# A change to a kernel

A Trainium2 kernel in Tile. Each change is traced through the code before it is run; then its result is given, and at the end why.

## The inputs

From the reference program:

~~~python
D_MODEL = 4096
BATCH = 1
SEQ = 256
DEPTH = 2
N_EVEN = (DEPTH + 1) // 2
N_ODD = DEPTH // 2
EPS = 1e-6
ROPE_THETA = 500000.0
HEAD_DIM = 128
ROT_DIM = HEAD_DIM // 4
S5_WIDTH = D_MODEL // 4
S5_GROUP = 16
S5_GROUPS = S5_WIDTH // S5_GROUP
S5_STATE = 64
DIL_PATTERNS = ((128, 1), (512, 4), (2048, 16))
N_DIL = len(DIL_PATTERNS)
DIL_HEADS = D_MODEL // 512
DIL_WIDTH = DIL_HEADS * HEAD_DIM
EVEN_IN = 2 * S5_WIDTH + 3 * N_DIL * DIL_WIDTH + DIL_WIDTH
EVEN_MIX = S5_WIDTH + DIL_WIDTH
MLA_HEADS = D_MODEL // HEAD_DIM
MLA_NOPE = HEAD_DIM - ROT_DIM
MLA_V = HEAD_DIM
Q_RANK = 1536
KV_RANK = 512
IDX_HEADS = D_MODEL // 128
IDX_DIM = 128
IDX_TOPK_MAX = 256
Q_BLOCK = 128
C_WIDTH = MLA_HEADS * MLA_V
ODD_IN = Q_RANK + KV_RANK + ROT_DIM + IDX_DIM + IDX_HEADS + C_WIDTH
kernel_name = 'hybrid_s5_dilated_dsa_trunk'
~~~

The reference program's inputs, by name, type and shape:

~~~text
x: float32 [1, 256, 4096]
even_norm: float32 [1, 4096]
even_w_in: float32 [1, 4096, 12288]
s5_lambda_re: float32 [1, 64, 64]
s5_lambda_im: float32 [1, 64, 64]
s5_log_step: float32 [1, 64]
s5_b_re: float32 [1, 64, 64, 16]
s5_b_im: float32 [1, 64, 64, 16]
s5_c_re: float32 [1, 64, 16, 64]
s5_c_im: float32 [1, 64, 16, 64]
s5_d: float32 [1, 1024]
s5_glu_w: float32 [1, 1024, 1024]
s5_glu_b: float32 [1, 1024]
even_w_out: float32 [1, 2048, 4096]
odd_norm: float32 [1, 4096]
odd_w_in: float32 [1, 4096, 6336]
mla_q_norm: float32 [1, 1536]
mla_kv_norm: float32 [1, 512]
idx_k_norm: float32 [1, 128]
mla_w_uq: float32 [1, 1536, 4096]
mla_w_uk: float32 [1, 512, 32, 96]
mla_w_uv: float32 [1, 512, 32, 128]
idx_w_q: float32 [1, 1536, 4096]
odd_w_out: float32 [1, 4096, 4096]
final_norm: float32 [4096]
~~~

## The kernel

This version passes the check below. Parts that the changes do not touch are left out, as marked.

~~~python
import math
import numpy as np
import concourse.bass as bass
import concourse.tile as tile
from concourse import mybir
F32 = mybir.dt.float32
F32R = mybir.dt.float32r
I32 = mybir.dt.int32
AF = mybir.ActivationFunctionType
OP = mybir.AluOpType
D = 4096
L = 256
EPS = 1e-6
# ... lines 14 to 47 left out
def _blocks(n):
    k = -(-n // 512)
    out, o = [], 0
    for i in range(k):
        w = min(-(-n // (k * 16)) * 16, n - o)
        out.append((o, w))
        o += w
    return out
def head_cols(h):
    c = []
    for g in range(3):
        for j in range(2):
            b = 2 * S5W + g * 3 * 1024 + j * 1024 + h * HD
            c.append(np.arange(b, b + HD))
    for g in range(3):
        b = 2 * S5W + g * 3 * 1024 + 2 * 1024 + h * HD
        c.append(np.arange(b, b + HD))
    b = 2 * S5W + 9 * 1024 + h * HD
    c.append(np.arange(b, b + HD))
    return np.concatenate(c)
def column_plan():
    plan = {}
    plan['even_in'] = ([np.arange(0, 1024)] + [head_cols(h) for h in range(NH_E)]
                       + [np.arange(1024, 2048)])
    cq = np.arange(0, QR)
    rest = np.arange(QR, QR + KVR + ROT + HD + NH)
    gate = np.arange(QR + KVR + ROT + HD + NH, 6336)
# ... lines 75 to 81 stand in the diff
    for g in range(8):
        c = []
        for h in range(4 * g, 4 * g + 4):
            c += [np.arange(h * HD + ROT, (h + 1) * HD), np.arange(h * HD, h * HD + ROT)]
        uq.append(np.concatenate(c))
    plan['uq'] = uq
    plan['uk'] = [np.arange(g * 384, (g + 1) * 384) for g in range(8)]
    plan['uv'] = [np.arange(g * 512, (g + 1) * 512) for g in range(8)]
    return plan
PER_STEP = {'uq': 2, 'uk': 2, 'uv': 2}
EVEN_OUT_K = list(range(8, 15)) + list(range(0, 8)) + [15]
def pack_weight(w, chunks, kper, korder=None):
    kt = w.shape[0] // 128
    korder = korder or list(range(kt))
    w3 = w.reshape(kt, 128, w.shape[1])
    out = []
    for cols in chunks:
        for s in range(0, kt, kper):
            blk = w3[korder[s:s + kper]][:, :, cols]
            out.append(blk.transpose(1, 0, 2).reshape(-1))
    return np.concatenate(out)
def lay_out(inp):
    f = {k: np.asarray(v) for k, v in inp.items()}
    a = {}
    x = f['x'][0]
    a['xtok'] = np.ascontiguousarray(x)
    a['xT'] = np.ascontiguousarray(x.T.reshape(8, 4, 128, L).transpose(0, 2, 1, 3).reshape(8, 128, 4 * L))
    plan = column_plan()
    a['w_even_in'] = pack_weight(f['even_w_in'][0], plan['even_in'], 1)
    a['w_glu'] = pack_weight(f['s5_glu_w'][0], plan['glu'], 1)
    a['w_even_out'] = pack_weight(f['even_w_out'][0], plan['even_out'], 1, EVEN_OUT_K)
    a['w_odd_in'] = pack_weight(f['odd_w_in'][0], plan['odd_in'], 1)
    a['w_iq'] = pack_weight(f['idx_w_q'][0], plan['iq'], 1)
# ... lines 115 to 121 stand in the diff
    put('ge', f['even_norm'][0].reshape(32, 128).T)
    put('go', f['odd_norm'][0].reshape(32, 128).T)
    put('gq', f['mla_q_norm'][0].reshape(12, 128).T)
    put('gkv', f['mla_kv_norm'][0].reshape(4, 128).T)
    def pairs(v):
        return v.reshape(NPAIR, 128).T
    put('lre', pairs(f['s5_lambda_re'][0]))
    put('lim', pairs(f['s5_lambda_im'][0]))
    put('lst', pairs(np.repeat(f['s5_log_step'][0][:, None], 64, 1)))
    put('sd', f['s5_d'][0].reshape(8, 128).T)
    put('nv', np.concatenate([np.arange(16), 16 * np.arange(16)]).astype(np.float32)[None])
    inv = (500000.0 ** (-np.arange(0, ROT, 2) / ROT)).astype(np.float32)
    ang = np.arange(L, dtype=np.float32)[:, None] * inv[None]
    c, s = np.cos(ang.astype(np.float64)).astype(np.float32), np.sin(ang.astype(np.float64)).astype(np.float32)
    rope = np.concatenate([c, c, -s, s], 1).reshape(2, 128, 64).transpose(1, 0, 2).reshape(128, 128)
    put('rope', rope)
    a['sp'] = sp
    i = np.arange(128)[:, None]
    j = np.arange(128)[None, :]
    mk = np.zeros((128, 3, 256), np.float32)
    for g, dil in enumerate((1, 4, 16)):
        same = (i - j) % dil == 0
        if g == 0:
            off = (i + 128 - j) <= 128
        else:
            off = same
        mk[:, g, :128] = np.where(off & same, 0.0, NEG)
        mk[:, g, 128:] = np.where((j <= i) & same, 0.0, NEG)
    a['mk'] = mk.reshape(128, 768)
    a['ident'] = np.eye(128, dtype=np.float32)
    def blockdiag(re, im):
        o = np.zeros((128, NPAIR, 2, 32), np.float32)
        for r, v in enumerate((re, im)):
# ... lines 155 to 158 left out
    a['bpad'] = np.ascontiguousarray(
# ... lines 160 to 163 left out
    a['gfin'] = f['final_norm'].reshape(1, D)
    return {k: np.ascontiguousarray(v) for k, v in a.items()}
SHAPES = {
    'xtok': (L, D), 'xT': (8, 128, 1024), 'w_even_in': (D * 12288,), 'w_glu': (1024 * 1024,),
    'w_even_out': (2048 * D,), 'w_odd_in': (D * 6336,), 'w_iq': (QR * D,), 'w_uq': (QR * D,),
    'w_uk': (KVR * 3072,), 'w_uv': (KVR * D,), 'w_odd_out': (D * D,), 'sp': (128, SPW),
    'mk': (128, 768), 'ident': (128, 128), 'bpad': (8, 128, 256), 'cpad': (128, 2048),
    'glub': (1, 1024), 'gkidx': (1, HD), 'gfin': (1, D),
}
class Chunk:
    def __init__(self, name, w, off, ks, kper, ncols, act, evac, req=None, begin=None):
# ... lines 175 to 180 stand in the diff
    def add(self, gen, rate=1.0, first=False):
        j = [gen, rate, 0.0, False]
        self.jobs.insert(0, j) if first else self.jobs.append(j)
        return j
    def step(self, j):
        if j[3]:
            return
        try:
# ... lines 189 to 192 left out
    def advance(self):
        for j in list(self.jobs):
# ... lines 195 to 198 left out
    def finish(self, j):
        while not j[3]:
            self.step(j)
def build(nc, t, debug=None, marks=None):
    with tile.TileContext(nc) as tc:
        _build(nc, tc, t, debug, marks)
def _build(nc, tc, t, debug, marks):
    from contextlib import ExitStack
    ctx = ExitStack()
    with ctx:
        cp = ctx.enter_context(tc.tile_pool(name="const", bufs=1))
        big = ctx.enter_context(tc.tile_pool(name="big", bufs=1))
        st = ctx.enter_context(tc.tile_pool(name="stream", bufs=1))
        ps = ctx.enter_context(tc.tile_pool(name="psum", bufs=1, space=bass.MemoryType.PSUM))
        dr = ctx.enter_context(tc.tile_pool(name="dram", bufs=1, space=bass.MemoryType.DRAM))
        ctx.enter_context(tc.manual_schedule())
        V, A, G, T, DMA = nc.vector, nc.scalar, nc.gpsimd, nc.tensor, nc.sync
        banks = [ps.tile([128, 512], F32, name=f"bank{i}") for i in range(8)]
        x2d = dr.tile([L, D], F32, name="x2d") if debug is None or 'x2' not in debug else debug['x2']
        gated = dr.tile([128, 2, D], F32, name="gated") if debug is None or 'gate' not in debug else debug['gate']
        main_set = list(range(6))
        side_set = [6, 7]
        rot = {'main': 0, 'side': 0}
        def side_bank():
            b = banks[side_set[rot['side'] % len(side_set)]]
# ... lines 224 to 227 left out
        mhalf = cp.tile([128, 2], F32, name="mhalf")
        rstd = cp.tile([128, 2], F32, name="rstd")
        ss = cp.tile([128, 2, 8], F32, name="ss")
        tmp2 = cp.tile([128, 4, 2], F32, name="tmp2")
# ... lines 232 to 235 left out
        steps = []
        side = Side()
        def add_chunk(c):
            n = len(c.ks) // c.kper
            for i in range(n):
                steps.append((c, i, i == 0, i == n - 1))
        raw, hl = {}, {}
        def dma(i):
            c, s, _, _ = steps[i]
            wd = c.kper * c.ncols
            r = st.tile([128, wd], F32, name="wr", tag="wr", bufs=3)
            o = c.off + s * 128 * wd
            DMA.dma_start(r, t[c.w][o:o + 128 * wd].rearrange("(p c) -> p c", p=128))
            raw[i] = r
        def split(i):
# ... lines 251 to 258 stand in the diff
        def matmul(i):
            c, s, first, last = steps[i]
            if first:
                nb = len(c.blocks)
# ... lines 263 to 287 stand in the diff
                V.tensor_tensor(lo, src, hi.bitcast(F32), op=OP.subtract)
            else:
                A.activation(hi, src, AF.Copy, scale=scale)
                V.scalar_tensor_tensor(lo, src, scale, hi.bitcast(F32), op0=OP.mult, op1=OP.subtract)
        def rsqrt(y, v):
            G.tensor_tensor(y, v, mhalf, op=OP.pow)
            a = tmp2[:, 3, :]
            G.tensor_tensor(a, y, y, op=OP.mult)
            G.tensor_tensor(a, a, v, op=OP.mult)
            G.tensor_scalar(a, a, -0.5, 1.5, op0=OP.mult, op1=OP.add)
            G.tensor_tensor(y, y, a, op=OP.mult)
        def total(v, sums):
            m = sums.shape[2]
            if m == 1:
                G.tensor_copy(v, sums[:, :, 0])
            else:
                G.tensor_tensor(v, sums[:, :, 0], sums[:, :, 1], op=OP.add)
                for k in range(2, m):
                    G.tensor_tensor(v, v, sums[:, :, k], op=OP.add)
        def rstd_of(y, sums, n):
            v = tmp2[:, 0, :]
            total(v, sums)
            G.tensor_scalar(v, v, 1.0 / n, EPS, op0=OP.mult, op1=OP.add)
            rsqrt(y, v)
        def factor_of(f, sums, n):
            v, r2 = tmp2[:, 1, :], tmp2[:, 2, :]
            total(v, sums)
            G.tensor_scalar(v, v, 1.0 / n, None, op0=OP.mult)
            G.tensor_tensor(r2, rstd, rstd, op=OP.mult)
            G.tensor_tensor(v, v, r2, op=OP.mult)
            G.tensor_scalar(v, v, EPS, None, op0=OP.add)
            rsqrt(f, v)
            G.tensor_tensor(f, f, rstd, op=OP.mult)
        def evac_scaled(c, dst, scale):
            k = 0
            for q in range(2):
                for b, (o, n) in enumerate(c.blocks):
                    src = c.banks[q][b][:, :n]
                    d = dst(q)[:, o:o + n]
                    if k % 2 == 0:
                        if scale is None:
                            A.activation(d, src, AF.Copy)
                        else:
                            A.activation(d, src, AF.Copy, scale=scale[:, q:q + 1])
                    else:
                        if scale is None:
                            V.tensor_copy(d, src)
                        else:
                            V.tensor_scalar(d, src, scale[:, q:q + 1], None, op0=OP.mult)
                    k += 1
        def rope_to(eng, v, m1, m2, tab_c, tab_s):
            eng.tensor_tensor(m1, v, tab_c, op=OP.mult)
            eng.tensor_tensor(m2[..., 0:16], v[..., 16:32], tab_s[..., 0:16], op=OP.mult)
            eng.tensor_tensor(m2[..., 16:32], v[..., 0:16], tab_s[..., 16:32], op=OP.mult)
            eng.tensor_tensor(v, m1, m2, op=OP.add)
        def rope_tabs(n):
            c = rope[:, :, None, 0:32].to_broadcast([128, 2, n, 32])
            s = rope[:, :, None, 32:64].to_broadcast([128, 2, n, 32])
            return c, s
        ep = ctx.enter_context(ExitStack())
        e = ep.enter_context(tc.tile_pool(name="even", bufs=1))
        xh = big.tile([128, 32, L], F32R, name="xh", tag="xh")
        xl = big.tile([128, 32, L], F32R, name="xl", tag="xl")
# ... lines 351 to 357 left out
        def x_dma(i, k0=0, k1=4):
            if k0 == 0:
                xpiece[i] = e.tile([128, 1024], F32, name="xp", tag="SP", bufs=2)
            DMA.dma_start(xpiece[i][:, k0 * L:k1 * L], t['xT'][i][:, k0 * L:k1 * L])
        def x_split(i, k0=0, k1=4):
            p = xpiece[i]
            for k in range(k0, k1):
                kt = 4 * i + k
# ... lines 366 to 372 stand in the diff
                DMA.dma_start(g, xt[:, :, i * 1024:(i + 1) * 1024])
                yield
                yield
                for q in range(2):
                    A.activation(g[:, q], g[:, q], AF.Square, accum_out=ss[:, q, i:i + 1])
                    yield
            rstd_of(rstd, ss[:, :, 0:4], D)
            yield
        s5 = {}
# ... lines 382 to 400 left out
        def bp_dma(b4):
            bp = e.tile([128, 4, 2, 32], F32, name="bp")
            DMA.dma_start(bp, t['bpad'][b4].rearrange("p (a r c) -> p a r c", a=4, r=2))
            bps[b4] = bp
        def s5_tables(b4):
# ... lines 406 to 409 left out
            kk, z = w['m2'][:, 0], w['m2'][:, 1]
# ... lines 411 to 461 left out
            tm = w['n2'][:, 0]
            crb = cr[:, :, None].to_broadcast([128, 4, 32])
            cib = ci[:, :, None].to_broadcast([128, 4, 32])
            G.tensor_tensor(bb[:, 0], bp[:, :, 0], crb, op=OP.mult)
            G.tensor_tensor(tm, bp[:, :, 1], cib, op=OP.mult)
            G.tensor_tensor(bb[:, 0], bb[:, 0], tm, op=OP.subtract)
            G.tensor_tensor(bb[:, 1], bp[:, :, 1], crb, op=OP.mult)
            G.tensor_tensor(tm, bp[:, :, 0], cib, op=OP.mult)
            G.tensor_tensor(bb[:, 1], bb[:, 1], tm, op=OP.add)
# ... lines 471 to 473 left out
            for r in range(2):
                T.transpose(bk[:, r * 128:(r + 1) * 128], bb[:, r].rearrange("p a c -> p (a c)"), ident)
            for j in range(4):
                rows = slice(32 * j, 32 * j + 32)
                A.activation(bt2[rows, b4 % 2, j], bk[rows, 0:256].rearrange("p (r s) -> p r s", r=2), AF.Copy)
            yield
        def s5_angle_table(p):
            ab = s5['ab', p // 4]
            q = p % 4
            tab = e.tile([128, 2, 16, 16], F32, name="tab", bufs=2)
            n2 = e.tile([128, 2, 16, 16], F32, name="n2", tag="n2")
            a2 = ab[:, :, q, 16:32]
            bc = ab[:, 0, q, 0:16]
            bs = ab[:, 1, q, 0:16]
            G.tensor_tensor(tab, a2[:, :, :, None].to_broadcast([128, 2, 16, 16]),
                            bc[:, None, None, :].to_broadcast([128, 2, 16, 16]), op=OP.mult)
            for r in range(2):
                G.tensor_tensor(n2[:, r], a2[:, 1 - r, :, None].to_broadcast([128, 16, 16]),
                                bs[:, None, :].to_broadcast([128, 16, 16]), op=OP.mult)
            G.tensor_tensor(tab[:, 0], tab[:, 0], n2[:, 0], op=OP.subtract)
# ... lines 494 to 499 stand in the diff
            DMA.dma_start(cpad, t['cpad'].rearrange("p (a r c) -> p a r c", a=NPAIR, r=2))
            dt, lr, mag = tiny("s5dt"), tiny("s5lr"), tiny("s5mag")
            ta, tb, a, b = tiny("s5ta"), tiny("s5tb"), tiny("s5a"), tiny("s5b")
            ki = e.tile([128, NPAIR], I32, name="s5ki")
            s5.update(lr=lr, mag=mag, ta=ta, tb=tb)
            pexp(dt, spc('lst'), a, b, ki)
            yield
            V.tensor_scalar(lr, spc('lre'), -1e-4, None, op0=OP.min)
            V.tensor_tensor(ta, lr, dt, op=OP.mult)
            pexp(mag, ta, a, b, ki)
            yield
            V.tensor_tensor(ta, spc('lim'), dt, op=OP.mult)
            V.tensor_scalar(b, ta, 1.0 / TWO_PI, RND, op0=OP.mult, op1=OP.add)
            V.tensor_scalar(b, b, -RND, None, op0=OP.add)
            V.scalar_tensor_tensor(ta, b, -C1, ta, op0=OP.mult, op1=OP.add)
            V.scalar_tensor_tensor(ta, b, -C2, ta, op0=OP.mult, op1=OP.add)
            V.tensor_scalar(a, ta, RND10, None, op0=OP.add)
            V.tensor_scalar(a, a, -RND10, None, op0=OP.add)
            V.tensor_tensor(tb, ta, a, op=OP.subtract)
            V.scalar_tensor_tensor(tb, b, -C3, tb, op0=OP.mult, op1=OP.add)
            V.tensor_copy(ta, a)
            V.tensor_scalar(cpad[:, :, 1], cpad[:, :, 1], -1.0, None, op0=OP.mult)
            yield
            for _ in s5_tables(0):
                yield
        def s5_main(stage):
            for i in range(4):
                bk = side_bank()
                for k in range(2):
                    ct = 2 * i + k
                    for q in range(2):
                        T.transpose(bk[:, k * L + q * 128:k * L + (q + 1) * 128],
                                    stage[:, q, ct * 128:(ct + 1) * 128], ident)
                A.activation(yT[:, 2 * i:2 * i + 2, :], bk.rearrange("p (k c) -> p k c", k=2), AF.Copy)
# ... lines 534 to 536 left out
            for b4 in range(8):
# ... lines 538 to 541 left out
                for j in range(4):
# ... lines 543 to 560 left out
                    mg = s5['mag'][:, p:p + 1].to_broadcast([128, L])
                    for r in range(2):
                        V.tensor_tensor_scan(sc[:, r], mg, m1[:, r], 0.0, op0=OP.mult, op1=OP.add)
                    sf = e.tile([128, 2, L], F32, name="sf", bufs=4)
# ... lines 565 to 569 left out
                    sfs.append(sf)
# ... lines 571 to 573 left out
                for r in range(2):
                    for j in range(4):
                        rows = slice(32 * j, 32 * j + 32)
                        T.matmul(bk[rows, :L], cpad[:, 4 * b4 + j, r, :], sfs[j][:, r, :], start=(r == 0), stop=(r == 1))
# ... lines 578 to 582 left out
                A.activation(g1, y, AF.Square)
                V.tensor_scalar(g1, g1, 0.044715, 1.0, op0=OP.mult, op1=OP.add)
                V.tensor_tensor(g1, g1, y, op=OP.mult)
                A.activation(g2, g1, AF.Tanh, scale=math.sqrt(2.0 / math.pi))
                V.scalar_tensor_tensor(y, g2, 1.0, y, op0=OP.add, op1=OP.mult)
                yield
            cur['yh'] = big.tile([128, 8, L], F32R, name="yh", tag="mha")
            cur['yl'] = big.tile([128, 8, L], F32R, name="yl", tag="mla")
            for k in range(0, 8, 2):
                split_to(cur['yh'][:, k:k + 2, :], cur['yl'][:, k:k + 2, :], yT[:, k:k + 2, :], 0.5)
                yield
        def even_head(h, stage):
            rr = e.tile([128, 2, 2, 6, 32], F32, name="rr", tag="n2")
            r1, r2 = rr[:, 0], rr[:, 1]
            zs = e.tile([128, 2, 128], F32, name="zs")
            mx = e.tile([128, 2, 3], F32, name="mx")
# ... lines 599 to 605 stand in the diff
            yield
            S = e.tile([128, 3, 384], F32, name="S", tag="SP", bufs=2)
            qk = {}
            def tr(g):
                bk = side_bank()
                for a in range(2):
                    for q in range(2):
                        T.transpose(bk[:, a * L + q * 128:a * L + (q + 1) * 128],
                                    stage[:, q, (2 * g + a) * 128:(2 * g + a + 1) * 128], ident)
                o = e.tile([128, 2, L], F32, name="qkT", bufs=2)
                A.activation(o, bk.rearrange("p (a c) -> p a c", a=2), AF.Copy)
                qk[g] = o
            def score(g):
                bk = side_bank()
                o = qk.pop(g)
                T.matmul(bk[:, 0:128], o[:, 0, 0:128], o[:, 1, 0:128], start=True, stop=True)
                T.matmul(bk[:, 128:384], o[:, 0, 128:256], o[:, 1, :], start=True, stop=True)
# ... lines 623 to 634 left out
            V.tensor_reduce(sm[:, 0], mx, op=OP.max, axis=mybir.AxisListType.X)
            V.tensor_scalar(sm[:, 0], sm[:, 0], -SCALE, None, op0=OP.mult)
            A.activation(S[:, :, 0:128], S[:, :, 0:128], AF.Exp, bias=sm[:, 0, 0:1], scale=SCALE,
                         accum_out=sm[:, 1, 0:1])
            A.activation(S[:, :, 128:384], S[:, :, 128:384], AF.Exp, bias=sm[:, 0, 1:2], scale=SCALE,
                         accum_out=sm[:, 1, 1:2])
# ... lines 641 to 652 left out
            for g in range(3):
                T.matmul(bk[:, 0:128], PT[:, g, 0:128], stage[:, 0, 768 + g * 128:896 + g * 128],
                         start=(g == 0), stop=(g == 2))
            for g in range(3):
                for a in range(2):
                    T.matmul(bk[:, 128:256], PT[:, g, 128 + a * 128:256 + a * 128],
# ... lines 659 to 666 left out
            for q in range(2):
                T.transpose(bk[:, q * 128:(q + 1) * 128], ob[:, q], ident)
            split_to(mhb[:, h, :], mlb[:, h, :], bk[:, :L])
            yield
        cur = {}
        def act_x(k):
            return xh[:, k, :], xl[:, k, :]
        woff = 0
        def req_u(k):
            while cur['xdone'] < k // 4:
                side.step(cur['x'])
        def x_gen():
            cur['xdone'] = 0
            for i in range(1, 8):
                if i + 1 < 8:
                    x_dma(i + 1)
                x_split(i, 0, 2)
                yield
                x_split(i, 2, 4)
                cur['xdone'] = i
# ... lines 687 to 694 stand in the diff
            side.finish(s5['prep'])
            stage = e.tile([128, 2, 1024], F32, name="ustage", tag="A")
            evac_scaled(c, lambda q: stage[:, q], rstd)
            s5['job'] = side.add(s5_main(stage), 0.55)
        add_chunk(Chunk('u', 'w_even_in', 0, list(range(32)), 1, 1024, act_x, evac_u, req=req_u, begin=begin_u))
        woff = D * 1024
        def evac_head(h):
            def f(c):
                if h > 0:
                    side.finish(cur['head'])
                stage = e.tile([128, 2, 1280], F32, name="hstage", tag="A")
                evac_scaled(c, lambda q: stage[:, q], rstd)
                cur['head'] = side.add(even_head(h, stage), 0.65, first=True)
            return f
        for h in range(NH_E):
            add_chunk(Chunk(f'h{h}', 'w_even_in', woff, list(range(32)), 1, 1280, act_x, evac_head(h)))
            woff += D * 1280
        def evac_z(c):
            side.finish(cur['head'])
            side.finish(s5['job'])
            z = e.tile([128, 2, 1024], F32, name="z", tag="A")
            evac_scaled(c, lambda q: z[:, q], rstd)
            cur['z'] = z
            def silu():
                for q in range(2):
                    for b in range(2):
                        zz = z[:, q, b * 512:(b + 1) * 512]
                        th = e.tile([128, 512], F32, name="zt", tag="tab", bufs=2)
                        A.activation(th, zz, AF.Tanh, scale=0.5)
                        V.scalar_tensor_tensor(zz, th, 1.0, zz, op0=OP.add, op1=OP.mult)
                        yield
            cur['zj'] = side.add(silu(), 1.0)
        add_chunk(Chunk('z', 'w_even_in', woff, list(range(32)), 1, 1024, act_x, evac_z))
        def begin_glu():
            gb = e.tile([128, 1024], F32, name="gb", tag="SP", bufs=2)
            DMA.dma_start(gb, t['glub'].to_broadcast([128, 1024]))
            cur['gb'] = gb
        def evac_glu(c):
            side.finish(cur['zj'])
            z, gb = cur['z'], cur['gb']
            for q in range(2):
                for b in range(2):
                    src = c.banks[q][b]
                    th = e.tile([128, 512], F32, name="gt", tag="tab", bufs=2)
                    V.tensor_tensor(th, src, gb[:, b * 512:(b + 1) * 512], op=OP.add)
                    A.activation(th, th, AF.Tanh, scale=0.5)
                    zz = z[:, q, b * 512:(b + 1) * 512]
                    V.scalar_tensor_tensor(zz, th, 1.0, zz, op0=OP.add, op1=OP.mult)
            mha = big.tile([128, 8, L], F32R, name="mha", tag="mha")
            mla = big.tile([128, 8, L], F32R, name="mla", tag="mla")
# ... lines 745 to 750 stand in the diff
                    bk = side_bank()
                    for k in range(2):
                        ct = 2 * i + k
                        for q in range(2):
                            T.transpose(bk[:, k * L + q * 128:k * L + (q + 1) * 128],
                                        z[:, q, ct * 128:(ct + 1) * 128], ident)
                    tm = e.tile([128, 2, L], F32, name="am", tag="m1")
                    V.scalar_tensor_tensor(tm, bk.rearrange("p (k c) -> p k c", k=2), 0.125,
                                           yT[:, 2 * i:2 * i + 2, :], op0=OP.mult, op1=OP.mult)
                    split_to(mha[:, 2 * i:2 * i + 2, :], mla[:, 2 * i:2 * i + 2, :], tm)
                    cur['adone'] = 2 * i + 2
                    yield
            cur['aj'] = side.add(aout(), 1.0)
        add_chunk(Chunk('glu', 'w_glu', 0, list(range(8)), 1, 1024,
                        lambda k: (cur['yh'][:, k, :], cur['yl'][:, k, :]), evac_glu, begin=begin_glu))
        x2h, x2l = {}, {}
        def act_mix(k):
            if k < 8:
                return cur['mha'][:, k, :], cur['mla'][:, k, :]
            return mhb[:, k - 8, :], mlb[:, k - 8, :]
        def req_mix(k):
            if k < 8:
                while cur['adone'] <= k or (k == 7 and not cur['aj'][3]):
                    side.step(cur['aj'])
        xres = {}
        def req_eo(i):
            def f(k):
                req_mix(k)
                if k == (7 if i == 0 else 9):
                    r = e.tile([128, 2, 1024], F32, name="x2s", tag="AB"[i % 2])
                    DMA.dma_start(r, t['xtok'].rearrange("(t p) c -> p t c", p=128)[:, :, i * 1024:(i + 1) * 1024])
                    xres[i] = r
            return f
        def evac_eo(i):
            def f(c):
                if i >= 2:
                    side.finish(cur['x2j', i - 2])
                if i == 0:
                    cur['x2h'] = big.tile([128, 32, L], F32R, name="x2h", tag="xh")
                    cur['x2l'] = big.tile([128, 32, L], F32R, name="x2l", tag="xl")
# ... lines 791 to 797 left out
                def g():
                    for q in range(2):
                        sq = e.tile([128, 1024], F32, name="sq", tag="SP", bufs=2)
                        A.activation(sq, r[:, q], AF.Square, accum_out=ss[:, q, i:i + 1])
                    yield
                    for u in range(4):
                        bk = side_bank()
                        for k in range(2):
                            ct = 2 * u + k
                            for q in range(2):
                                T.transpose(bk[:, k * L + q * 128:k * L + (q + 1) * 128],
                                            r[:, q, ct * 128:(ct + 1) * 128], ident)
                        for k in range(2):
                            kt = 8 * i + 2 * u + k
                            split_to(cur['x2h'][:, kt, :], cur['x2l'][:, kt, :], bk[:, k * L:(k + 1) * L], spc('go', kt))
                        cur['x2done'] = 8 * i + 2 * u + 2
                        yield
                    if i == 3:
                        rstd_of(rstd, ss[:, :, 0:4], D)
                        yield
                cur['x2j', i] = side.add(g(), 0.5)
            return f
        for i in range(4):
            add_chunk(Chunk(f'eo{i}', 'w_even_out', i * 2048 * 1024, EVEN_OUT_K, 1, 1024, act_mix, evac_eo(i),
                            req=req_eo(i)))
# ... lines 823 to 832 left out
            o = od['stack'].enter_context(tc.tile_pool(name="odd", bufs=1))
# ... lines 834 to 869 left out
            def g():
                for q in range(2):
                    sq = o.tile([128, 1152], F32, name="sq")
                    A.activation(sq, stage[:, q], AF.Square, accum_out=ss[:, q, 0:1])
                yield
                yield from cq_split(stage, 0, 9, 0, norm_col)
            od['j1'] = side.add(g(), 0.5)
        def evac_a2(c):
# ... lines 878 to 885 left out
            def g():
                for q in range(2):
                    sq = o.tile([128, 1152], F32, name="sq")
                    A.activation(sq[:, 0:384], stage[:, q, 0:384], AF.Square, accum_out=ss[:, q, 1:2])
                    A.activation(sq[:, 0:512], stage[:, q, c_kv:c_kr], AF.Square, accum_out=ss[:, q, 2:3])
                    A.activation(sq[:, 0:128], stage[:, q, c_ki:c_wi], AF.Square, accum_out=ss[:, q, 3:4])
                factor_of(fq, ss[:, :, 0:2], QR)
                factor_of(fkv, ss[:, :, 2:3], KVR)
                factor_of(fki, ss[:, :, 3:4], HD)
                yield
                yield from cq_split(stage, 0, 3, 9, norm_col)
                kn = o.tile([128, 2, HD], F32, name="kn")
                for q in range(2):
                    V.tensor_scalar(stage[:, q, c_kv:c_kr], stage[:, q, c_kv:c_kr], fkv[:, q:q + 1], None, op0=OP.mult)
                    V.tensor_scalar(krope[:, q], stage[:, q, c_kr:c_ki], rstd[:, q:q + 1], None, op0=OP.mult)
                    V.scalar_tensor_tensor(kn[:, q], stage[:, q, c_ki:c_wi], fki[:, q:q + 1], od['gki'],
                                           op0=OP.mult, op1=OP.mult)
                    V.tensor_scalar(wi[:, q], stage[:, q, c_wi:c_wi + 32], rstd[:, q:q + 1],
                                    (NH ** -0.5) * (HD ** -0.5), op0=OP.mult, op1=OP.mult)
                r1 = o.tile([128, 2, 32], F32, name="r1")
                r2 = o.tile([128, 2, 32], F32, name="r2")
                rope_to(G, krope, r1, r2, rope[:, :, 0:32], rope[:, :, 32:64])
                rope_to(G, kn[:, :, 0:32], r1, r2, rope[:, :, 0:32], rope[:, :, 32:64])
                yield
                yield from cq_split(stage, c_kv, 4, 12, norm_col)
                bk = side_bank()
                for q in range(2):
                    T.transpose(bk[:, q * 128:(q + 1) * 128], kn[:, q], ident)
                A.activation(kiT, bk[:, :L], AF.Copy)
                yield
            od['j2'] = side.add(g(), 0.5)
        off = 0
        add_chunk(Chunk('a1', 'w_odd_in', 0, list(range(32)), 1, 1152, act_x2, evac_a1, req=req_x2))
        off = D * 1152
# ... lines 920 to 930 left out
                def g():
                    yield
                    for q in range(2):
                        for b in range(2):
                            v = xg[:, q, b * 512:(b + 1) * 512]
                            th = o.tile([128, 512], F32, name="th", bufs=2)
                            A.activation(th, v, AF.Tanh, scale=0.5)
                            V.scalar_tensor_tensor(v, th, 1.0, v, op0=OP.add, op1=OP.mult)
                            yield
                        G.dma_start(gated[:, q, i * 1024:(i + 1) * 1024], xg[:, q])
# ... lines 941 to 966 left out
                        V.tensor_scalar(od['acc'][:, s0:s1], rl[:, s0:s1], w, None, op0=OP.mult)
                    else:
                        V.scalar_tensor_tensor(od['acc'][:, s0:s1], rl[:, s0:s1], w, od['acc'][:, s0:s1],
                                               op0=OP.mult, op1=OP.add)
# ... lines 971 to 982 left out
        def begin_iq(i):
            def f():
                if i == 0:
                    side.finish(od['j2'])
                    od['acc'] = od['p'].tile([128, 384], F32, name="iacc")
# ... lines 988 to 990 left out
        def evac_iq(i):
            def f(c):
# ... lines 993 to 997 left out
                r1 = o.tile([128, 2, 8, 32], F32, name="ir1")
                r2 = o.tile([128, 2, 8, 32], F32, name="ir2")
# ... lines 1000 to 1007 left out
        def topk():
# ... lines 1009 to 1011 left out
            acc, cm = od['acc'], od['mk']
# ... lines 1013 to 1076 left out
        def evac_uv(g):
            def f(c):
# ... lines 1079 to 1083 left out
                gt = u['p'].tile([128, 2, 512], F32, name="gt", bufs=3)
# ... lines 1085 to 1087 left out
        def evac_uq(g):
            def f(c):
# ... lines 1090 to 1092 left out
                r1 = p.tile([128, 2, 4, 32], F32, name="ur1")
                r2 = p.tile([128, 2, 4, 32], F32, name="ur2")
# ... lines 1095 to 1100 left out
        def mla_all():
            p = u['p']
            st_ = {}
            def s_tr(h):
                q4, ks = u['q', h // 4], u['k'][h // 4 % 2]
# ... lines 1106 to 1138 left out
            def s_pv(h):
# ... lines 1140 to 1142 left out
                v, gt = u['v', h // 4], u['g', h // 4]
                hs = slice((h % 4) * 128, (h % 4 + 1) * 128)
                T.matmul(bk[:, 0:128], PT[:, 0:128], v[:, 0, hs], start=True, stop=True)
                T.matmul(bk[:, 128:256], PT[:, 128:256], v[:, 0, hs], start=True, stop=False)
                T.matmul(bk[:, 128:256], PT[:, 256:384], v[:, 1, hs], start=False, stop=True)
                ob = p.tile([128, 2, 128], F32, name="uob", bufs=2)
                for q in range(2):
                    V.scalar_tensor_tensor(ob[:, q], bk[:, q * 128:(q + 1) * 128], sm[:, 3, q:q + 1], gt[:, q, hs],
# ... lines 1151 to 1153 left out
            def s_ot(h):
                ob = st_.pop(('ob', h))
                bk = side_bank()
                for q in range(2):
                    T.transpose(bk[:, q * 128:(q + 1) * 128], ob[:, q], ident)
# ... lines 1159 to 1168 left out
                    h = k - i
                    if 0 <= h < NH:
                        stages[i](h)
                        yield
        for g in range(8):
            add_chunk(Chunk(f'uk{g}', 'w_uk', g * KVR * 384, list(range(4)), 2, 384, act_kv, evac_uk(g), begin=begin_uk(g)))
            add_chunk(Chunk(f'uv{g}', 'w_uv', g * KVR * 512, list(range(4)), 2, 512, act_kv, evac_uv(g)))
            add_chunk(Chunk(f'uq{g}', 'w_uq', g * QR * 512, list(range(12)), 2, 512, act_cq, evac_uq(g)))
# ... lines 1177 to 1201 stand in the diff
                if i == 1:
# ... lines 1203 to 1243 stand in the diff
        x_dma(0, 1, 4)
        dma(1)
        x_dma(1)
        dma(2)
        DMA.dma_start(ident, t['ident'])
        G.memset(mhalf, -0.5)
        x_split(0, 0, 1)
        split(0)
        x_split(0, 1, 4)
        split(1)
        n = len(steps)
        for i in range(n):
            c, s, first, last = steps[i]
# ... lines 1257 to 1260 left out
            if first and c.begin:
                c.begin()
            if not first:
                side.advance()
            if c.req:
                for kk in range(c.kper):
                    c.req(c.ks[s * c.kper + kk])
            matmul(i)
            if last:
                c.evac(c)
        if 'stack' in u:
            u['stack'].close()
# ... lines 1273 to 1285 left out
~~~

## The check

Each version is built for the chip and then run in the instruction-level simulator with its race detector on. The run must end, and the outputs must be finite and agree with the reference within bounds. A version can fail by a data race, a semaphore race, a deadlock, NaN or inf, wrong values, a read of memory that it has not written, or a refusal by the build. The simulator fills memory that was never written with NaN and refuses most reads of bytes that still belong to an earlier tile. Tile gives a tile its slot at its first write; tiles of one tag take their slots in the order in which the code first writes them, while other ready work may be reordered; a deadlock over slots is found when the kernel is built.

## Change 1, to the kernel above

~~~diff
--- before.py
+++ after.py
@@ -75,7 +75,7 @@
     plan['odd_in'] = ([cq[:1152], np.concatenate([cq[1152:], rest])]
                       + [gate[i * 1024:(i + 1) * 1024] for i in range(4)])
     plan['even_out'] = [np.arange(i * 1024, (i + 1) * 1024) for i in range(4)]
-    plan['odd_out'] = plan['even_out']
+    plan['odd_out'] = plan['even_out'][:3] + [np.arange(3072, 3584), np.arange(3584, 4096)]
     plan['iq'] = plan['even_out']
     plan['glu'] = [np.arange(1024)]
     uq = []
@@ -115,7 +115,8 @@
     a['w_uq'] = pack_weight(f['mla_w_uq'][0], plan['uq'], 2)
     a['w_uk'] = pack_weight(f['mla_w_uk'][0].reshape(KVR, -1), plan['uk'], 2)
     a['w_uv'] = pack_weight(f['mla_w_uv'][0].reshape(KVR, -1), plan['uv'], 2)
-    a['w_odd_out'] = pack_weight(f['odd_w_out'][0], plan['odd_out'], 1)
+    a['w_odd_out'] = np.concatenate([pack_weight(f['odd_w_out'][0], plan['odd_out'][:3], 1),
+                                     pack_weight(f['odd_w_out'][0], plan['odd_out'][3:], 2)])
     sp = np.zeros((128, SPW), np.float32)
     def put(n, v):
         sp[:, SP[n][0]:SP[n][1]] = v
@@ -175,6 +176,7 @@
         self.name, self.w, self.off, self.ks, self.kper, self.ncols = name, w, off, ks, kper, ncols
         self.act, self.evac, self.req, self.begin = act, evac, req, begin
         self.blocks = _blocks(ncols)
+        self.defer, self.mid = 0, None
 class Side:
     def __init__(self):
         self.jobs = []
@@ -251,8 +253,12 @@
             c = steps[i][0]
             wd = c.kper * c.ncols
             r = raw.pop(i)
-            h = st.tile([128, wd], F32R, name="wh", tag="wh", bufs=3)
-            l = st.tile([128, wd], F32R, name="wl", tag="wl", bufs=3)
+            if c.defer and steps[i][1] >= len(c.ks) // c.kper - c.defer:
+                h = u['f'].tile([128, wd], F32R, name="dh", bufs=c.defer)
+                l = u['f'].tile([128, wd], F32R, name="dl", bufs=c.defer)
+            else:
+                h = st.tile([128, wd], F32R, name="wh", tag="wh", bufs=3)
+                l = st.tile([128, wd], F32R, name="wl", tag="wl", bufs=3)
             A.activation(h, r, AF.Copy)
             V.tensor_tensor(l, r, h.bitcast(F32), op=OP.subtract)
             hl[i] = (h, l)
@@ -263,25 +269,38 @@
                 c.banks = [[banks[main_set[(rot['main'] + q * nb + b) % len(main_set)]] for b in range(nb)]
                            for q in range(2)]
                 rot['main'] += 2 * nb
-            h, l = hl.pop(i)
+            hls = hl.pop(i)
+            n = len(c.ks) // c.kper
+            if not c.defer or s < n - c.defer:
+                for q in range(2):
+                    products(c, s, q, hls)
+                return
+            c.kept = getattr(c, 'kept', []) + [(s, hls)]
+            products(c, s, 0, hls)
+            if last:
+                c.mid(c)
+                for s, hls in c.kept:
+                    products(c, s, 1, hls)
+        def products(c, s, q, hls):
+            h, l = hls
             h0 = None
-            for q in range(2):
-                tok = slice(q * 128, (q + 1) * 128)
-                for kk in range(c.kper):
-                    xh, xl = c.act(c.ks[s * c.kper + kk])
-                    f0 = first and kk == 0
-                    l0 = last and kk == c.kper - 1
-                    b0 = kk * c.ncols
-                    for b, (o, n) in enumerate(c.blocks):
-                        acc = c.banks[q][b][:, :n]
-                        m = T.matmul(acc, xh[:, tok], h[:, b0 + o:b0 + o + n], start=f0, stop=False)
-                        h0 = h0 or m
-                        T.matmul(acc, xh[:, tok], l[:, b0 + o:b0 + o + n], start=False, stop=False)
-                    for b, (o, n) in enumerate(c.blocks):
-                        acc = c.banks[q][b][:, :n]
-                        m = T.matmul(acc, xl[:, tok], h[:, b0 + o:b0 + o + n], start=False, stop=l0)
+            tok = slice(q * 128, (q + 1) * 128)
+            n = len(c.ks) // c.kper
+            for kk in range(c.kper):
+                xh, xl = c.act(c.ks[s * c.kper + kk])
+                f0 = s == 0 and kk == 0
+                l0 = s == n - 1 and kk == c.kper - 1
+                b0 = kk * c.ncols
+                for b, (o, n_) in enumerate(c.blocks):
+                    acc = c.banks[q][b][:, :n_]
+                    m = T.matmul(acc, xh[:, tok], h[:, b0 + o:b0 + o + n_], start=f0, stop=False)
+                    h0 = h0 or m
+                    T.matmul(acc, xh[:, tok], l[:, b0 + o:b0 + o + n_], start=False, stop=False)
+                for b, (o, n_) in enumerate(c.blocks):
+                    acc = c.banks[q][b][:, :n_]
+                    m = T.matmul(acc, xl[:, tok], h[:, b0 + o:b0 + o + n_], start=False, stop=l0)
             if marks is not None:
-                marks.append((c.name, s, h0.ins.name if hasattr(h0,'ins') else h0.name, m.ins.name if hasattr(m,'ins') else m.name, c.kper*2*3*sum(n/2.4+2.5 for _,n in c.blocks)))
+                marks.append((c.name, s, h0.ins.name if hasattr(h0,'ins') else h0.name, m.ins.name if hasattr(m,'ins') else m.name, c.kper*3*sum(n_/2.4+2.5 for _,n_ in c.blocks)))
         def split_to(hi, lo, src, scale=None):
             if scale is None:
                 A.activation(hi, src, AF.Copy)
@@ -366,7 +385,7 @@
                 split_to(xh[:, kt, :], xl[:, kt, :], p[:, k * L:(k + 1) * L], spc('ge', kt))
         def sums_gen():
             xt = t['xtok'].rearrange("(t p) c -> p t c", p=128)
-            for _ in range(3):
+            for _ in range(7):
                 yield
             for i in range(4):
                 g = e.tile([128, 2, 1024], F32, name="xs", tag="A")
@@ -494,6 +513,8 @@
             G.tensor_tensor(tab[:, 1], tab[:, 1], n2[:, 1], op=OP.add)
             s5['tab', p] = tab.rearrange("p r a b -> p r (a b)")
         def s5_prep():
+            for _ in range(5):
+                yield
             DMA.dma_start(mk, t['mk'].rearrange("p (g c) -> p g c", g=3))
             bp_dma(0)
             G.memset(bt2, 0.0)
@@ -599,7 +620,9 @@
             sm = e.tile([128, 4, 2], F32, name="sm")
             v6 = stage[:, :, 0:768].rearrange("p t (n c) -> p t n c", n=6)[:, :, :, 0:32]
             c6, s6 = rope_tabs(6)
-            rope_to(G, v6, r1, r2, c6, s6)
+            rope_to(G, v6[:, 0], r1[:, 0], r2[:, 0], c6[:, 0], s6[:, 0])
+            yield
+            rope_to(G, v6[:, 1], r1[:, 1], r2[:, 1], c6[:, 1], s6[:, 1])
             A.activation(zs, stage[:, :, 1152:1280], AF.Tanh, scale=0.5)
             V.scalar_tensor_tensor(zs, zs, 1.0, stage[:, :, 1152:1280], op0=OP.add, op1=OP.mult)
             yield
@@ -687,8 +710,8 @@
                 yield
         def begin_u():
             cur['xdone'] = 0
-            s5['prep'] = side.add(s5_prep(), 0.5)
-            cur['sums'] = side.add(sums_gen(), 0.68)
+            s5['prep'] = side.add(s5_prep(), 0.6)
+            cur['sums'] = side.add(sums_gen(), 0.8)
             cur['x'] = side.add(x_gen(), 0.6)
         def evac_u(c):
             side.finish(cur['sums'])
@@ -745,6 +768,7 @@
             cur['mha'], cur['mla'] = mha, mla
             cur['adone'] = 0
             def aout():
+                yield
                 yield
                 yield
                 for i in range(4):
@@ -1177,25 +1201,30 @@
         fin = {}
         def act_o(k):
             return u['oh'][:, k, :], u['ol'][:, k, :]
+        OUT_COLS = [(0, 1024), (1024, 2048), (2048, 3072), (3072, 3584), (3584, 4096)]
+        DEFER = 5
         def req_oo(i):
+            c0, c1 = OUT_COLS[i]
             def f(k):
-                p = u['p']
                 while u['odone'] <= k:
                     side.step(u['j'])
-                if k == 22:
+                if k == 20:
                     if i == 0:
+                        side.finish(u['j'])
+                        u['stack'].close()
+                        u['stack'] = ctx.enter_context(ExitStack())
+                        u['f'] = u['stack'].enter_context(tc.tile_pool(name="final", bufs=1))
                         for q in range(2):
                             for b in range(2):
                                 fin[q, b] = big.tile([128, 2048], F32, name=f"x3_{q}{b}",
                                                      tag=('mha', 'mla', 'mhb', 'mlb')[2 * q + b])
+                    p = u['f']
                     xd = x2d.rearrange("(t p) c -> p t c", p=128)
-                    for b in range(2):
-                        r = p.tile([128, 2, 512], F32, name="x2r", tag="gt", bufs=3)
-                        DMA.dma_start(r, xd[:, :, i * 1024 + b * 512:i * 1024 + (b + 1) * 512])
-                        fin['r', i, b] = r
-                    gf = p.tile([128, 1024], F32, name="gf", tag="v", bufs=3)
-                    DMA.dma_start(gf, t['gfin'][:, i * 1024:(i + 1) * 1024].to_broadcast([128, 1024]))
-                    fin['g', i] = gf
+                    r = p.tile([128, 2, c1 - c0], F32, name="x2r")
+                    DMA.dma_start(r, xd[:, :, c0:c1])
+                    gf = p.tile([128, c1 - c0], F32, name="gf", bufs=2)
+                    DMA.dma_start(gf, t['gfin'][:, c0:c1].to_broadcast([128, c1 - c0]))
+                    fin['r', i], fin['g', i] = r, gf
             return f
         def begin_oo(i):
             def f():
@@ -1203,41 +1232,57 @@
                     main_set[:] = list(range(8))
                     rot['main'] = 4
             return f
+        def out_col(q, c0, c1):
+            return fin[q, c0 // 2048][:, c0 % 2048:c0 % 2048 + c1 - c0]
+        def add_residual(c, i, q):
+            c0, c1 = OUT_COLS[i]
+            r, gf = fin['r', i][:, q], fin['g', i]
+            parts = []
+            for b, (o, n) in enumerate(c.blocks):
+                d = out_col(q, c0 + o, c0 + o + n)
+                V.tensor_tensor(d, c.banks[q][b][:, :n], r[:, o:o + n], op=OP.add)
+                sl = (c0 + o) // 512
+                A.activation(r[:, o:o + n], d, AF.Square, accum_out=ss[:, q, sl:sl + 1])
+                parts.append((d, gf[:, o:o + n]))
+            return parts
+        def finish_token(c, q):
+            for d, gg in add_residual(c, 4, q):
+                V.tensor_tensor(d, d, gg, op=OP.mult)
+            v, y, a = tmp2[:, 0, q:q + 1], rstd[:, q:q + 1], tmp2[:, 3, q:q + 1]
+            V.tensor_reduce(v, ss[:, q, :], op=OP.add, axis=mybir.AxisListType.X)
+            G.tensor_scalar(v, v, 1.0 / D, EPS, op0=OP.mult, op1=OP.add)
+            G.tensor_tensor(y, v, mhalf[:, 0:1], op=OP.pow)
+            G.tensor_tensor(a, y, y, op=OP.mult)
+            G.tensor_tensor(a, a, v, op=OP.mult)
+            G.tensor_scalar(a, a, -0.5, 1.5, op0=OP.mult, op1=OP.add)
+            G.tensor_tensor(y, y, a, op=OP.mult)
+            for k in range(4):
+                d = out_col(q, k * 1024, (k + 1) * 1024)
+                if k % 2 == 0:
+                    V.tensor_scalar(d, d, y, None, op0=OP.mult)
+                else:
+                    A.activation(d, d, AF.Copy, scale=y)
+                (DMA if k % 2 == 0 else A).dma_start(t['out'][q * 128:(q + 1) * 128, k * 1024:(k + 1) * 1024], d)
         def evac_oo(i):
             def f(c):
-                gf = fin.pop(('g', i))
-                parts = []
-                for q in range(2):
-                    d = fin[q, i // 2][:, (i % 2) * 1024:(i % 2 + 1) * 1024]
-                    for b in range(2):
-                        cs = slice(b * 512, (b + 1) * 512)
-                        r = fin['r', i, b][:, q]
-                        V.tensor_tensor(d[:, cs], c.banks[q][b], r, op=OP.add)
-                        A.activation(r, d[:, cs], AF.Square, accum_out=ss[:, q, 2 * i + b:2 * i + b + 1])
-                        parts.append((d[:, cs], gf[:, cs]))
+                if i == 4:
+                    finish_token(c, 1)
+                    return
+                parts = add_residual(c, i, 0) + add_residual(c, i, 1)
                 def g():
                     for d, gg in parts:
                         G.tensor_tensor(d, d, gg, op=OP.mult)
                         yield
-                if i < 3:
-                    fin['j'] = side.add(g(), 0.5)
-                    return
-                for d, gg in parts:
-                    V.tensor_tensor(d, d, gg, op=OP.mult)
-                rstd_of(rstd, ss, D)
-                for q in range(2):
-                    for k in range(4):
-                        d = fin[q, k // 2][:, (k % 2) * 1024:(k % 2 + 1) * 1024]
-                        if k % 2 == 0:
-                            V.tensor_scalar(d, d, rstd[:, q:q + 1], None, op0=OP.mult)
-                        else:
-                            A.activation(d, d, AF.Copy, scale=rstd[:, q:q + 1])
-                        (DMA if k % 2 == 0 else A).dma_start(
-                            t['out'][q * 128:(q + 1) * 128, k * 1024:(k + 1) * 1024], d)
+                fin['j'] = side.add(g(), 0.5)
             return f
-        for i in range(4):
-            add_chunk(Chunk(f'oo{i}', 'w_odd_out', i * D * 1024, list(range(32)), 1, 1024, act_o, evac_oo(i),
-                            req=req_oo(i), begin=begin_oo(i)))
+        off = 0
+        for i, (c0, c1) in enumerate(OUT_COLS):
+            c = Chunk(f'oo{i}', 'w_odd_out', off, list(range(32)), 1 if i < 3 else 2, c1 - c0, act_o, evac_oo(i),
+                      req=req_oo(i), begin=begin_oo(i))
+            if i == 4:
+                c.defer, c.mid = DEFER, lambda c: finish_token(c, 0)
+            add_chunk(c)
+            off += D * (c1 - c0)
         DMA.dma_start(sp, t['sp'])
         x_dma(0, 0, 1)
         dma(0)
~~~

### Trace

1. The hunks, in order.
- `plan['odd_out']`: four column chunks become five, 1024, 1024, 1024, 512, 512.
- `w_odd_out`: first three packed with kper 1, last two with kper 2.
- `Chunk`: new `defer`, `mid`.
- `split`: late steps of a deferred chunk use tags `dh`, `dl` in pool `final`.
- `matmul`/`products`: token loop moved out; token 1 of deferred steps is multiplied after `mid`.
- `sums_gen`, `s5_prep`, `begin_u`: more idle yields, other rates.
- `even_head`: the rope of q and k is split in two with a `yield` between; touches `rr`, tag `n2`.
- `aout`: one more yield.
- Output phase: `u['stack']` closed early, pool `final` opened; tags `x2r`, `gf`; per-token finish using `ss`, `tmp2`, `rstd`.

2. Weight layout. Offsets: three chunks of D*1024, then D*512 twice, total D*4096, equal to `(D * D,)`. For kper 2, `blk.transpose(1, 0, 2)` gives each partition two runs of 512. `wd` = 1024, and `b0 = kk * c.ncols` is 0 or 512. Step stride is `128 * wd`, 16 steps. Layout and reads agree.

3. Accumulation flags. `f0 = s == 0 and kk == 0`; `l0 = s == n - 1 and kk == c.kper - 1`. For oo4, n = 16 and steps 11 to 15 are deferred. Token 0 runs s = 0..15 and stops at 15. Token 1 runs 0..10, then after `mid` 11..15, stopping at 15. Each token has one start and one stop. Other chunks keep the old order. The Trainium skill's PSUM page says that a start clears bits over a whole bank; does a start hit another open group? `_blocks(512)` is one block, and every block has its own bank. No.

4. Banks. At oo1 `rot['main'] = 4`, so it takes 4..7; oo2 takes 0..3; oo3 takes 4 and 5; oo4 takes 6 and 7. In `mid` the vector engine reads bank 6 while TensorE writes bank 7 afterwards. Different banks, so no collision.

5. Deferred tiles. `dh` and `dl` have `bufs=c.defer` = 5 and five steps use them, so no slot recycles. `u['f']` is opened at k = 20 of oo0, long before oo4 is split. `final` holds 8 KiB `x2r`, 8 KiB `gf` and 40 KiB of `dh`/`dl`, 56 KiB. The total with the hidden allocations cannot be formed. The homes of `u['oh']` and `u['ol']` are also in left-out lines, so no verdict comes from the early close; `side.finish(u['j'])` precedes it.

6. `gf` with 2 slots. `gf` of i = 4 takes the slot of i = 2. That one's job has four multiplies at rate 0.5; 15 advances of oo3 give about seven steps. Done in time. The oo3 job has two multiplies and finishes in oo4 before step 15, so the output DMA at `mid` sees scaled columns. `x2r` with one slot: the last access of r(i) is in evac of oo(i), before r(i+1) is loaded.

7. `finish_token`. `sl = (c0 + o) // 512` covers 0..7, so all of `ss[:, q, :]` is written before the reduce. `v`, `y`, `a` are [128,1] slices in SBUF; the GpSimd operands touch no PSUM. `out_col(q, 3072, 4096)` is `fin[q, 1][:, 1024:2048]`. Indices hold.

8. `sums_gen` and `s5_prep` delays. Are they still complete before use? `evac_u` calls `side.finish` on both before `ustage` and `s5_main`. `xs` tiles are consumed one after another in tag `A`. These close. The `aout` yield is covered by `req_mix`, which steps the job until it is ready.

9. `even_head`. `rr = e.tile([128, 2, 2, 6, 32], F32, name="rr", tag="n2")` has one slot. The first half writes `r1[:, 0]` and `r2[:, 0]`, so `rr` takes the slot. Then the new `yield`. The second half writes `r1[:, 1]` and `r2[:, 1]` of the same tile. Before the change all four GpSimd operations were traced without a yield. Who else takes tag `n2`? `s5_angle_table`: `n2 = e.tile([128, 2, 16, 16], F32, name="n2", tag="n2")`, also one slot, written by `G.tensor_tensor(n2[:, r], ...)`. It belongs to the `s5_main` job, which runs beside the heads.

10. Can a step of `s5_main` fall into the gap? The head is inserted first, rate 0.65, and `s5_main` has 0.55. With the credit that `[gen, rate, 0.0, False]` suggests (the lines of `advance` are left out), the head's credit is 0.65, then 1.30 (first half), then 0.95, then 1.60 (second half). After the first half, in the same advance, `s5_main` is served. For head 0 that is advance 33 of `s5_main`: 31 * 0.55 = 17.05, then 17.60, then 18.15, so step 18 runs in the gap. The next six heads give steps 35, 52, 69, 86, 103 and 120. The gap contains a step of `s5_main` at every one of these heads.

11. Is one of those steps an angle table? The places of the calls are in left-out lines. There are 32 pairs, each needing a `tab`, spread over roughly 136 steps. The steps hit are 17 apart, so for three or four steps per pair they pass through every phase within a few heads. A hit is likely though not shown.

12. Consequence of a hit. GpSimd trace order becomes: first half on `rr`, the angle table's write of `n2`, second half on `rr`. The `n2` tile needs the slot of `rr`, whose release depends on all of its accessors, the second half included. The kernel runs under `tc.manual_schedule()`, and that second half stands behind the `n2` write on the same engine. The write waits for a release that only a later instruction of its own queue can bring. Could the scheduler lift the second half ahead, since it is ready? Other ready work may be reordered, but the name `manual_schedule` suggests program order; the printed lines do not settle this. `req_mix`, which demands `cur['aj'][3]` before the next tag `A` tile is made, is written as if a tile's accesses must all be traced before its slot is reused.

13. Weighing. The output phase, the packing and the PSUM groups hold by the printed lines. The unresolved risk is the yield inside the lifetime of `rr` in a one-slot tag shared with a concurrently stepped job. If it is met, the build finds a cycle over slots, ahead of any simulation. The forecast is a deadlock, with a remaining chance that no angle table lands in the gap or that the order is relaxed.

Verdict before the run: it deadlocks (chance of passing: 36 in 100).

### Result

The version deadlocked.

~~~text
DeadlockException: Deadlock detected!
Tile n2_2938 (needed by I-2940, InstTensorTensor from kernel.py::510) is waiting for a slot of tag 'n2' (without tag= or offset=, a tile's tag is its name) of pool 'even' (bufs=1); all of that tag's slots are held by rr_2929.
Tile wr_3172 (needed by I-3173, InstDMACopy from kernel.py::250) is waiting for a slot of tag 'wr' (without tag= or offset=, a tile's tag is its name) of pool 'stream' (bufs=3); all of that tag's slots are held by wr_3062, wr_3103, wr_3134.
If the tiles on a line above must be live at the same time, raise bufs= for their tag or give some of them another tag.
  line 1328, in kernel: build(nc, t)
  line 205, in build: with tile.TileContext(nc) as tc:
~~~

## Trying a fix

Step 12 found this fault: `n2_2938`, wanted by I-2940 at line 510 in `s5_angle_table`, waits behind `rr_2929` in the one slot of `n2`; `wr_3172` only queues up behind. A separate `rr` per half keeps the new `yield` and needs no space.

~~~diff
--- before.py
+++ after.py
@@ -614,6 +614,4 @@
                 yield
         def even_head(h, stage):
-            rr = e.tile([128, 2, 2, 6, 32], F32, name="rr", tag="n2")
-            r1, r2 = rr[:, 0], rr[:, 1]
             zs = e.tile([128, 2, 128], F32, name="zs")
             mx = e.tile([128, 2, 3], F32, name="mx")
@@ -621,7 +619,9 @@
             v6 = stage[:, :, 0:768].rearrange("p t (n c) -> p t n c", n=6)[:, :, :, 0:32]
             c6, s6 = rope_tabs(6)
-            rope_to(G, v6[:, 0], r1[:, 0], r2[:, 0], c6[:, 0], s6[:, 0])
-            yield
-            rope_to(G, v6[:, 1], r1[:, 1], r2[:, 1], c6[:, 1], s6[:, 1])
+            rr = e.tile([128, 2, 6, 32], F32, name="rr", tag="n2")
+            rope_to(G, v6[:, 0], rr[:, 0], rr[:, 1], c6[:, 0], s6[:, 0])
+            yield
+            rr = e.tile([128, 2, 6, 32], F32, name="rr", tag="n2")
+            rope_to(G, v6[:, 1], rr[:, 0], rr[:, 1], c6[:, 1], s6[:, 1])
             A.activation(zs, stage[:, :, 1152:1280], AF.Tanh, scale=0.5)
             V.scalar_tensor_tensor(zs, zs, 1.0, stage[:, :, 1152:1280], op0=OP.add, op1=OP.mult)
~~~

Each `rr` is now written and last read inside one step, so an angle table in the gap finds the slot released by earlier instructions. Each tile is 1.5 KiB per partition instead of 3 KiB, so the tag cannot grow. Two risks remain: a left-out `n2` tile of `s5_tables` that lives across a yield, and a fault hidden so far in the output phase, where the pool holding earlier tiles is closed early. Neither is shown by printed lines. Chance of passing: 77 in 100.

The patched version passed the check.

The run confirms that one `rr` per half ends the deadlock, and that the output phase passes the check; the patched version was not run on a chip. The patch cures the fault for the check and gives up nothing of the change: the new `yield` stays. A tag of its own for `rr` would need additional space, whose total the printed lines do not give.

## Why change 1 failed

When all slots of a tag are held, the first write of its next tile waits until all accesses of a tile that holds one are done. If every tile that holds one has an access that can only run after that write, they wait for each other; here the second half of the rope stood behind the `n2` write on GpSimd and was not lifted ahead. The rule comes from the message and the stated slot rule. Before the change, the whole `rope_to` on `rr` was traced in one step without a `yield`, so no other job could write an `n2` tile in the middle.

On a chip. The build stops while the instructions are being ordered, so no program exists and nothing reaches a chip.

The trace in hindsight. The forecast was right, and by the true cause: steps 9 and 12 decided it. The result settles step 11's doubt, since an `n2` tile does meet a held `rr`, and step 12's, since the second half was not lifted ahead.

Step 10 recounts: 31 * 0.55 = 17.05, 32 gives 17.60, 33 gives 18.15. Its credit rule, the later step numbers 35 to 120, and step 11's "roughly 136 steps" rested on left-out lines; step 12's reading of `manual_schedule()` rested on its name. The result does not tell which head was hit.

Step 13 named no second fault. The output phase is unchanged in the patched version and passed, so step 5's open question about the early close is answered for this check.

To carry over. When a yield is put into a generator job, list each tile alive across it and check whether another job stepped in between first writes a tile of the same tag while all of that tag's slots are held.
